# A change to a kernel

A Trainium2 kernel in Tile for eight cores. Each change is traced through the code before it is run; then its result is given, and at the end why.

## The inputs

From the reference program:

~~~python
D_MODEL = 1024
BATCH = 1
SEQ = 256
DEPTH = 2
N_EVEN = (DEPTH + 1) // 2
N_ODD = DEPTH // 2
NORM_EPS = 1e-5
SSD_HEADS = 16
SSD_HEAD_DIM = 64
SSD_INNER = SSD_HEADS * SSD_HEAD_DIM
SSD_GROUPS = 2
SSD_STATE = 128
SSD_CONV = 4
SSD_CHUNK = 128
SSD_CONV_DIM = SSD_INNER + 2 * SSD_GROUPS * SSD_STATE
DT_MIN = 1e-3
DT_MAX = 1e-1
MOBA_HEADS = 8
MOBA_HEAD_DIM = 128
MOBA_INNER = MOBA_HEADS * MOBA_HEAD_DIM
MOBA_BLOCK = 256
MOBA_TOPK = 3
MOBA_QCHUNK = 32
Z_END = SSD_INNER
XBC_END = Z_END + SSD_CONV_DIM
DT_END = XBC_END + SSD_HEADS
Q_END = DT_END + MOBA_INNER
K_END = Q_END + MOBA_INNER
V_END = K_END + MOBA_INNER
EVEN_IN = V_END + MOBA_INNER
EVEN_MIX = SSD_INNER + MOBA_INNER
DIL_HEADS = 16
DIL_HEAD_DIM = 128
DIL_INNER = DIL_HEADS * DIL_HEAD_DIM
DIL_PATTERNS = ((128, 1), (512, 4), (2048, 16))
DIL_QBLOCK = 128
ODD_IN = 4 * DIL_INNER
kernel_name = 'hybrid_ssd_moba_dilated'
_drawn_inputs = setup_float32
def setup_float32(seed: int = 0) -> dict:
    key = jax.random.key(0)
    ks = jax.random.split(key, 16)
    f32 = jnp.float32
    def nrm(k, shape, scale):
        return jax.random.normal(k, shape, f32) * scale
    x = nrm(ks[0], (BATCH, SEQ, D_MODEL), 1.0)
    even_norm = 1.0 + nrm(ks[1], (N_EVEN, D_MODEL), 0.02)
    even_w_in = nrm(ks[2], (N_EVEN, D_MODEL, EVEN_IN), D_MODEL ** -0.5)
    ssd_conv_w = nrm(ks[3], (N_EVEN, SSD_CONV, SSD_CONV_DIM), SSD_CONV ** -0.5)
    ssd_conv_b = nrm(ks[4], (N_EVEN, SSD_CONV_DIM), 0.02)
    dt0 = jnp.exp(jax.random.uniform(ks[5], (N_EVEN, SSD_HEADS), f32, math.log(DT_MIN), math.log(DT_MAX)))
    ssd_dt_bias = dt0 + jnp.log(-jnp.expm1(-dt0))
    ssd_a_log = jnp.log(jax.random.uniform(ks[6], (N_EVEN, SSD_HEADS), f32, 1.0, 16.0))
    ssd_d = 1.0 + nrm(ks[7], (N_EVEN, SSD_HEADS), 0.02)
    ssd_norm = 1.0 + nrm(ks[8], (N_EVEN, SSD_INNER), 0.02)
    even_w_out = nrm(ks[9], (N_EVEN, EVEN_MIX, D_MODEL), EVEN_MIX ** -0.5)
    odd_norm = 1.0 + nrm(ks[10], (N_ODD, D_MODEL), 0.02)
    odd_w_in = nrm(ks[11], (N_ODD, D_MODEL, ODD_IN), D_MODEL ** -0.5)
    odd_w_out = nrm(ks[12], (N_ODD, DIL_INNER, D_MODEL), DIL_INNER ** -0.5)
    final_norm = 1.0 + nrm(ks[13], (D_MODEL,), 0.02)
    return {'x': x, 'even_norm': even_norm, 'even_w_in': even_w_in, 'ssd_conv_w': ssd_conv_w,
            'ssd_conv_b': ssd_conv_b, 'ssd_dt_bias': ssd_dt_bias, 'ssd_a_log': ssd_a_log,
            'ssd_d': ssd_d, 'ssd_norm': ssd_norm, 'even_w_out': even_w_out,
            'odd_norm': odd_norm, 'odd_w_in': odd_w_in, 'odd_w_out': odd_w_out,
            'final_norm': final_norm}
def setup_float32(seed=0):
    import zlib
    import numpy as np
    out = dict(_drawn_inputs(seed))
    spreads = {}
    factors = {'even_norm': 2.849,
     'ssd_conv_b': 3.601,
     'ssd_d': 24.595,
     'ssd_norm': 5.301,
     'odd_norm': 8.0,
     'final_norm': 7.501}
    for name, (base, spread) in spreads.items():
        noise = np.random.default_rng([zlib.crc32(name.encode()), seed]).standard_normal(out[name].shape)
        drawn = base * np.exp(spread * noise) if base else spread * noise
        out[name] = jnp.asarray(drawn.astype(out[name].dtype))
    for name, factor in factors.items():
        out[name] = (out[name] * factor).astype(out[name].dtype)
    return out
def setup_inputs():
    return {k: jnp.asarray(v).astype(jnp.bfloat16) for k, v in setup_float32(0).items()}
~~~

## The kernel

This version passes the check below.

~~~python
import math
from contextlib import ExitStack
import numpy as np
import concourse.bass as bass
from concourse import mybir
F32 = mybir.dt.float32
F16 = mybir.dt.float16
BF16 = mybir.dt.bfloat16
ACT = mybir.ActivationFunctionType
OP = mybir.AluOpType
AX = mybir.AxisListType
GROUPS = [list(range(8))]
NEG = -1.0e30
KORD = tuple(range(8))
EPS = 1e-5
US = 2.0**-10
def input_shard_spec():
    eight = ("core_a", "core_b", "hbm")
    return {
        "even_w_out": (None, None, eight),
        "odd_w_out": (None, None, eight),
        "odd_norm": (None, eight),
        "final_norm": (eight,),
        "ssd_norm": (None, eight),
        "ssd_dt_bias": (None, eight),
        "ssd_a_log": (None, eight),
        "ssd_d": (None, eight),
    }
def _tables():
    i = np.arange(128)
    q = i[:, None]
    k = i[None, :]
    def logc(d):
        c = ((d >= 0) & (d <= 128)).astype(np.float64)
        c = c + ((d >= 0) & (d % 4 == 0)) + ((d >= 0) & (d % 16 == 0))
        with np.errstate(divide="ignore"):
            return np.where(c > 0, np.log(np.maximum(c, 1e-9)), NEG)
    dil = np.concatenate([logc(q - k), logc(q + 128 - k), logc(q - k)], 1)
    sel = np.zeros((8, 2))
    sel[:4, 0] = 1.0
    sel[4:, 1] = 1.0
    dil = np.where(dil > NEG, dil * 128.0**0.5, NEG)
    return dil.astype(np.float32), sel.astype(np.float32)
def kernel(tc, ins, outs):
    nc = tc.nc
    out = outs[0]
    dil_np, sel_np = _tables()
    dil_d = nc.inline_tensor(dil_np, name="dil_table")
    sel_d = nc.inline_tensor(sel_np, name="sel_table")
    sb = tc.sbuf_pool(name="sb", bufs=1)
    ps = tc.psum_pool(name="ps", bufs=1)
    with sb as sb, ps as ps, tc.manual_schedule(), ExitStack() as es:
        def S(shape, dt, name):
            return sb.tile(shape, dt, name=name, tag=name)
        def P(shape, dt, name, tag, bufs=2):
            return ps.tile(shape, dt, name=name, tag=tag, bufs={"tr": 2, "pj": 3, "mi": 1, "at": 2}[tag])
        x_sb = S([128, 2, 1024], BF16, "x_sb")
        xd = ins["x"][0].rearrange("(t p) c -> p t c", p=128)
        nc.sync.dma_start(out=x_sb[:, 0, :], in_=xd[:, 0, :])
        g0r = S([8, 128], BF16, "g0r")
        nc.scalar.dma_start(out=g0r[:], in_=ins["even_norm"][0].rearrange("(t p) -> t p", p=128))
        nc.scalar.dma_start(out=x_sb[:, 1, :], in_=xd[:, 1, :])
        nc.scalar.preload_act_table_set("natural_log_exp_and_others")
        hb = S([128, 3, 2], BF16, "hb")
        nc.scalar.dma_start(out=hb[:, 0, :], in_=ins["ssd_dt_bias"][0:1, :].to_broadcast([128, 2]))
        nc.scalar.dma_start(out=hb[:, 1, :], in_=ins["ssd_a_log"][0:1, :].to_broadcast([128, 2]))
        idf = S([128, 128], F32, "idf")
        nc.gpsimd.memset(idf[:], 1.0)
        nc.gpsimd.affine_select(out=idf[:], in_=idf[:], compare_op=OP.is_equal, fill=0.0, base=0, pattern=[[-1, 128]], channel_multiplier=1)
        pidg = nc.gpsimd.partition_id()
        cwr = S([4, 192], BF16, "cwr")
        cb = S([1, 192], BF16, "cb")
        cwd = ins["ssd_conv_w"][0]
        cbd = ins["ssd_conv_b"]
        for dst, src in ((cwr, cwd), (cb, cbd)):
            nc.gpsimd.dma_start(out=dst[:, 128:192], in_=src[:, bass.ds(pidg * 64 + 1024, 64)])
            nc.gpsimd.dma_start(out=dst[:, 0:128], in_=src[:, bass.ds(pidg * 128, 128)])
        sel = S([8, 2], F32, "sel")
        xc = S([128, 2, 128], BF16, "xc")
        gf = S([128, 128], BF16, "gf")
        pid = nc.sync.partition_id()
        w_in = ins["even_w_in"][0].rearrange("(t p) n -> p t n", p=128)
        wdt = S([128, 8, 2], BF16, "wdt")
        W0 = {n: S([128, 8, 128], BF16, "w0" + n) for n in "xqkzvg"}
        W0["b"] = S([128, 8, 64], BF16, "w0b")
        def wcol(dst, off, a=0, b=8):
            return nc.sync.dma_start(out=dst, in_=w_in[:, a:b, bass.ds(off, dst.shape[-1])])
        wcol(W0["b"][:], pid * 64 + 2048)
        wcol(wdt[:], pid * 2 + 2560)
        wcol(W0["x"][:], pid * 128 + 1024)
        nc.sync.dma_start(out=hb[:, 2, :], in_=ins["ssd_d"][0:1, :].to_broadcast([128, 2]))
        wcol(W0["q"][:], pid * 128 + 2576)
        wcol(W0["k"][:], pid * 128 + 3600)
        wcol(W0["z"][:], pid * 128)
        idb = S([128, 128], BF16, "idb")
        nc.vector.tensor_copy(idb[:], idf[:])
        warm = S([128, 256], BF16, "warm")
        nc.vector.memset(warm[:], 0.0)
        idh = S([128, 128], F16, "idh")
        nc.vector.tensor_copy(idh[:], idf[:])
        idh64 = S([128, 128], F16, "idh64")
        nc.vector.tensor_scalar(idh64[:], idf[:], 64.0, None, op0=OP.mult)
        one16 = S([16, 128], BF16, "one16")
        nc.vector.memset(one16[:], 1.0)
        oneb = S([128, 2], BF16, "oneb")
        nc.vector.memset(oneb[:], 1.0)
        lon = S([2, 1], F32, "lon")
        nc.vector.memset(lon[:], -1.0)
        nc.vector.memset(lon[0:1, :], 0.0)
        halfb = S([1, 256], BF16, "halfb")
        nc.vector.memset(halfb[:], 0.5)
        epst = S([128, 1], F32, "epst")
        nc.vector.memset(epst[:], EPS)
        lnus = S([128, 1], F32, "lnus")
        nc.vector.memset(lnus[:], -math.log(US))
        prex = S([128, 259], F16, "prex")
        preb = S([64, 259], F16, "preb")
        for pr in (prex, preb):
            nc.vector.memset(pr[:, 0:3], 0.0)
        def keep_warm(n, tag="mi"):
            p = P([128, 256], F32, "pwarm", tag)
            for _ in range(n):
                nc.tensor.matmul(p[:], lhsT=warm[:, 0:128], rhs=warm[:], start=True, stop=True)
        wo0 = S([128, 16, 128], BF16, "wo0")
        wo0d = ins["even_w_out"][0].rearrange("(t p) c -> p t c", p=128)
        wo1 = S([128, 16, 128], BF16, "wo1")
        w1 = ins["odd_w_in"][0].rearrange("(t p) n -> p t n", p=128)
        W1 = {n: S([128, 8, 256], BF16, "w1" + n) for n in "qkvg"}
        dil = S([128, 384], F32, "dil")
        def after(load, producer):
            tc.add_manual_dep(load.ins, producer.ins.name, mybir.DependencyInfo(mybir.DependencyClass.Sync, mybir.DependencyReason.DATA), reason="let the exchange go first")
        def rsq(dst, src, n):
            nc.scalar.activation(dst, src, ACT.Ln, bias=epst[: dst.shape[0], :], scale=1.0 / n)
            nc.scalar.activation(dst, dst, ACT.Exp, scale=-0.5)
        def hilo(dst, src, scale):
            nc.vector.tensor_scalar(dst[:, 0], src, scale, None, op0=OP.mult)
            stt(dst[:, 1], src, scale, dst[:, 0], OP.mult, OP.subtract)
        def mm(out, lhsT, rhs, start=True, stop=True):
            nc.tensor.matmul(out, lhsT=lhsT, rhs=rhs, start=start, stop=stop)
        def stt(out, in0, scalar, in1, op0, op1):
            return nc.vector.scalar_tensor_tensor(out, in0, scalar, in1, op0=op0, op1=op1)
        def load1(j, dep, a=0, b=8):
            n = "qkvg"[j]
            i = nc.sync.dma_start(out=W1[n][:, a:b], in_=w1[:, a:b, bass.ds(pid * 256 + j * 2048, 256)])
            if dep is not None:
                after(i, dep)
        bca = S([64, 8, 256], F16, "bca")
        st0a = S([8, 256], F32, "st0a")
        yma = [S([128, 8, 128], F16, f"yma{t}") for t in range(2)]
        ysa = S([128, 8, 256], F16, "ysa")
        x1a = [S([128, 8, 128], F16, f"x1a{t}") for t in range(2)]
        st1a = S([16, 256], BF16, "st1a")
        yoa = [[S([128, 8, 128], BF16, f"yoa{t}{h}") for h in range(2)] for t in range(2)]
        fsa = [S([128, 8, 1], F32, f"fsa{t}") for t in range(2)]
        fa = [S([128, 8, 128], BF16, f"fa{t}") for t in range(2)]
        shared = [bca, st0a, *yma, ysa, *x1a, st1a, *yoa[0], *yoa[1], *fsa, *fa]
        col = es.enter_context(tc.collective(replica_groups=GROUPS, shared_outs=[a[:] for a in shared], sems=len(shared)))
        slot = {id(a): s for a, s in zip(shared, col.sems)}
        def bcast(dst, src, pat="R p f -> S p R f"):
            inc = col.remote_dma_broadcast_einops(dst[:], src, remote_sem=slot[id(dst)], repeat=pat)
            col.wait_inc(slot[id(dst)], inc, acquire=[dst[:]])
        tri = S([128, 256], F32, "tri")
        nc.gpsimd.memset(tri[:], 1.0)
        nc.gpsimd.affine_select(out=tri[:], in_=tri[:], compare_op=OP.is_ge, fill=0.0, base=0, pattern=[[1, 256]], channel_multiplier=-1)
        mqk = S([128, 256], F32, "mqk")
        nc.gpsimd.memset(mqk[:], 0.0)
        nc.gpsimd.affine_select(out=mqk[:], in_=mqk[:], compare_op=OP.is_ge, fill=NEG, base=128, pattern=[[-1, 256]], channel_multiplier=1)
        ssq = S([128, 2], F32, "ssq")
        junk = S([128, 2, 1024], BF16, "junk")
        rcol = S([128, 2], F32, "rcol")
        acol = S([128, 2], F32, "acol")
        pidx = nc.vector.partition_id()
        pidv = pidx // 4 * 2
        pidx = pidx * 128
        keep_warm(8)
        xt = [[P([128, 4, 128], BF16, f"xt{t}{a}", "pj" if t else "tr", 3 if t else 2) for a in range(2)] for t in range(2)]
        pg0 = P([128, 8], BF16, "pg0", "mi")
        for t in range(2):
            for c in range(8):
                nc.tensor.transpose(xt[t][c // 4][:, c % 4, :], x_sb[:, t, c * 128 : (c + 1) * 128], idb[:])
                if t == 0 and c == 3:
                    nc.tensor.transpose(pg0[:], g0r[:], idb[0:8, 0:8])
        g0f = S([128, 8], F32, "g0f")
        nc.vector.tensor_copy(g0f[:], pg0[:])
        xg = S([128, 8, 256], F16, "xg")
        for t in range(2):
            nc.scalar.activation(junk[:, t], x_sb[:, t, :], ACT.Square, accum_out=ssq[:, t : t + 1])
        for t in range(2):
            for a in range(2):
                cs, ts = slice(4 * a, 4 * a + 4), slice(t * 128, (t + 1) * 128)
                if t == 1 and a == 1:
                    for c in range(4, 8):
                        nc.scalar.activation(xg[:, c, ts], xt[t][a][:, c - 4, :], ACT.Copy, scale=g0f[:, c : c + 1])
                else:
                    nc.vector.tensor_tensor(xg[:, cs, ts], xt[t][a][:], g0f[:, cs].unsqueeze(2).to_broadcast([128, 4, 128]), op=OP.mult)
        rsq(rcol[:], ssq[:], 1024.0)
        nc.scalar.activation(acol[:], hb[:, 1, :], ACT.Exp)
        btb = S([128, 2], F32, "btb")
        nc.gpsimd.tensor_copy(btb[:], hb[:, 0, :])
        gs = S([128, 2], BF16, "gs")
        nc.sync.dma_start(out=gs[:, 0:1], in_=ins["ssd_norm"][0].rearrange("(p o) -> p o", o=1), allow_slow_non_contiguous=True)
        nc.sync.dma_start(out=gs[:, 1:2], in_=ins["odd_norm"][0].rearrange("(p o) -> p o", o=1), allow_slow_non_contiguous=True)
        nc.sync.dma_start(out=sel[:], in_=sel_d[:, :])
        pcw = P([128, 2, 4], BF16, "pcw", "mi")
        nc.tensor.transpose(pcw[0:64, 1, :], cwr[:, 128:192], idb[0:4, 0:4])
        nc.tensor.transpose(pcw[:, 0, :], cwr[:, 0:128], idb[0:4, 0:4])
        cwf = S([128, 2, 4], F32, "cwf")
        nc.vector.tensor_scalar(cwf[0:64, 1, :], pcw[0:64, 1, :], 0.5, None, op0=OP.mult)
        nc.vector.tensor_scalar(cwf[:, 0, :], pcw[:, 0, :], 0.5, None, op0=OP.mult)
        cdx = S([128, 4, 128], BF16, "cdx")
        cdb = S([64, 4, 64], BF16, "cdb")
        rhl = S([128, 2, 2], F16, "rhl")
        hilo(rhl, rcol[:], 2.0**7)
        for i in range(4):
            nc.gpsimd.tensor_scalar(cdx[:, i, :], idb[:], cwf[:, 0, i : i + 1], None, op0=OP.mult)
        for i in range(2):
            nc.vector.tensor_scalar(cdb[:, i, :], idb[0:64, 0:64], cwf[0:64, 1, i : i + 1], None, op0=OP.mult)
        for i in range(2, 4):
            nc.scalar.activation(cdb[:, i, :], idb[0:64, 0:64], ACT.Copy, scale=cwf[0:64, 1, i : i + 1])
        def projT(n, tag="pj", ks=(0, 8)):
            m = W0[n].shape[-1]
            p = P([m, 256], F32, "p0" + n, tag) if ks[0] == 0 else pp[n]
            for k in KORD[ks[0] : ks[1]]:
                mm(p[:], W0[n][:, k, :], xg[:, k, :], k == KORD[0], k == KORD[-1])
            return p
        pp = {"b": P([64, 256], F32, "p0b", "pj")}
        pdt = P([128, 2, 2], F32, "pdt", "at")
        for t in range(2):
            for k in KORD:
                mm(pp["b"][:, t * 128 : (t + 1) * 128], W0["b"][:, k, :], xg[:, k, t * 128 : (t + 1) * 128], k == KORD[0], k == KORD[-1])
            for k in KORD:
                mm(pdt[:, t, :], xg[:, k, t * 128 : (t + 1) * 128], wdt[:, k, :], k == KORD[0], k == KORD[-1])
        dtv = S([128, 2, 2], F32, "dtv")
        for t in range(2):
            stt(dtv[:, t, :], pdt[:, t, :], rcol[:, t : t + 1], btb[:], OP.mult, OP.add)
        dabs = S([128, 2, 2], F32, "dabs")
        nc.scalar.activation(dabs[:], dtv[:], ACT.Abs)
        nc.scalar.activation(dabs[:], dabs[:], ACT.Exp, scale=-1.0)
        nc.scalar.activation(dabs[:], dabs[:], ACT.Ln, bias=1.0)
        nc.scalar.preload_act_table_set("exp_and_others")
        pp["x"] = projT("x", "pj", (0, 3))
        rbc = S([128, 256], F32, "rbc")
        prb = P([128, 256], F32, "prb", "at")
        for t in range(2):
            for i in range(2):
                mm(prb[:, t * 128 : (t + 1) * 128], rhl[:, i, t : t + 1].to_broadcast([128, 128]), idh[:], i == 0, i == 1)
        projT("x", "pj", (3, 8))
        nc.vector.tensor_scalar(rbc[:], prb[:], 2.0**-7, None, op0=OP.mult)
        nc.vector.tensor_tensor(preb[:, 3:259], pp["b"][:], rbc[0:64, :], op=OP.mult)
        pp["q"] = projT("q", "tr", (0, 3))
        dts = S([128, 2, 2], F32, "dts")
        stt(dts[:], dtv[:], 0.0, dabs[:], OP.max, OP.add)
        acc = S([128, 2, 2], F32, "acc")
        for t in range(2):
            stt(acc[:, t, :], dts[:, t, :], -1.0, acol[:], OP.mult, OP.mult)
        def conv(name, d, pre, cbs):
            n = d.shape[0]
            pc = P([n, 256], F32, "pc" + name, "pj")
            for i in range(4):
                mm(pc[:], d[:, i, :], pre[:, i : i + 256], i == 0, False)
            mm(pc[:], cbs, halfb[:], False, True)
            return pc
        itanh = []
        def tanh(w, name):
            th = S([w.shape[0], 256], F32, "th" + name)
            itanh.append(nc.scalar.activation(th[:], w, ACT.Tanh))
            return th
        def silu(dst, w, name):
            return stt(dst, tanh(w, name)[:], 1.0, w, OP.add, OP.mult)
        pc = conv("b", cdb, preb, cb[:, 128:192])
        pdc = P([128, 2, 2], F32, "pdc", "mi")
        mm(pdc[:].rearrange("p t h -> p (t h)"), tri[:, 0:128], acc[:].rearrange("p t h -> p (t h)"), True, False)
        mm(pdc[:, 1, :], tri[:, 128:256], acc[:, 0, :], False, True)
        projT("q", "tr", (3, 8))
        nc.vector.tensor_tensor(prex[:, 3:259], pp["x"][:], rbc[:], op=OP.mult)
        bct = S([64, 256], F16, "bct")
        silu(bct[:], pc[:], "b")
        bcast(bca, bct[:])
        dcol = S([128, 1], F32, "dcol")
        for h in range(2):
            nc.gpsimd.tensor_copy(dcol[h * 64 : (h + 1) * 64, :], hb[h * 64 : (h + 1) * 64, 2, h : h + 1])
        ddiag = S([128, 128], F16, "ddiag")
        nc.gpsimd.tensor_scalar(ddiag[:], idh[:], dcol[:], None, op0=OP.mult)
        rsc = S([128, 2], F32, "rsc")
        nc.gpsimd.tensor_scalar(rsc[:], rcol[:], -(128.0 ** -0.5), None, op0=OP.mult)
        gsu = S([128, 1], F32, "gsu")
        nc.gpsimd.tensor_scalar(gsu[:], gs[:, 0:1], US, None, op0=OP.mult)
        gsf = S([128, 1], F32, "gsf")
        nc.gpsimd.tensor_copy(gsf[:], gs[:, 1:2])
        wcol(W0["g"][:, 0:4], pid * 128 + 5648, 0, 4)
        after(wcol(W0["g"][:, 4:8], pid * 128 + 5648, 4, 8), itanh[0])
        wcol(W0["v"][:], pid * 128 + 4624)
        nc.sync.dma_start(out=wo0[:, 0:8, :], in_=wo0d[:, 0:8, :])
        nc.sync.dma_start(out=wo0[:, 8:16, :], in_=wo0d[:, 8:16, :])
        load1(0, None, 0, 2)
        qT = S([128, 256], F16, "qT")
        nc.scalar.copy(qT[:], pp["q"][:])
        dac = S([128, 2, 2], F32, "dac")
        nc.vector.tensor_copy(dac[:], pdc[:])
        dhl = S([128, 2, 2, 2], F16, "dhl")
        hilo(dhl, dac[:], 2.0**-6)
        nc.vector.tensor_copy(xc[:], x_sb[:, :, bass.ds(pidx, 128)])
        xsT = S([128, 256], F16, "xsT")
        pc = conv("x", cdx, prex, cb[:, 0:128])
        silu(xsT[:], pc[:], "x")
        pb = P([128, 2, 256], F32, "pda", "at")
        for h in range(2):
            for t in range(2):
                for i in range(2):
                    mm(pb[:, h, t * 128 : (t + 1) * 128], dhl[:, i, t, h : h + 1].to_broadcast([128, 128]), idh64[:], i == 0, i == 1)
        ee = []
        for h in range(2):
            sg = S([128, 384], F32, f"seg{h}")
            e = S([128, 384], F16, f"ee{h}")
            nc.scalar.activation(sg[:, 0:256], pb[:, h, :], ACT.Relu, bias=dac[:, 0, h : h + 1], scale=-1.0)
            nc.scalar.activation(sg[:, 256:384], pb[:, h, 128:256], ACT.Relu, bias=dac[:, 1, h : h + 1], scale=-1.0)
            nc.scalar.activation(e[:], sg[:], ACT.Exp, scale=-1.0)
            ee.append(e)
        xdt = S([128, 4, 64], F16, "xdt")
        dts64 = S([128, 2, 2], F32, "dts64")
        nc.vector.tensor_scalar(dts64[:], dts[:], 2.0**6, None, op0=OP.mult)
        pp["z"] = projT("z")
        ptx = P([128, 2, 128], F16, "ptx", "tr")
        for t in range(2):
            nc.tensor.transpose(ptx[:, t, :], xsT[:, t * 128 : (t + 1) * 128], idh[:])
        bcs = S([64, 2, 2, 256], F16, "bcs")
        for j in range(2):
            nc.vector.tensor_copy(bcs[:, j], bca[:, bass.ds(pidv + 4 * j, 2), :])
        zw = S([128, 256], F32, "zw")
        stt(zw[:], pp["z"][:], 0.5, rbc[:], OP.mult, OP.mult)
        thz = tanh(zw[:], "z")
        nc.vector.tensor_tensor(xdt[:], ptx[:].rearrange("p t (h d) -> p (t h) d", h=2), dts64[:].rearrange("p t h -> p (t h)").unsqueeze(2).to_broadcast([128, 4, 64]), op=OP.mult)
        psc = P([128, 384], F32, "psc", "at")
        for a, b, q0 in ((0, 256, 0), (256, 384, 128)):
            for i in range(2):
                mm(psc[:, a:b], bcs[:, 0, i, q0 : q0 + 128], bcs[:, 1, i, q0:256], i == 0, i == 1)
        pp["k"] = projT("k")
        scb = S([128, 384], F16, "scb")
        stt(scb[:, 0:256], psc[:, 0:256], 2.0**-6, tri[:], OP.mult, OP.mult)
        stt(scb[:, 256:384], psc[:, 256:384], 2.0**-6, tri[:, 0:128], OP.mult, OP.mult)
        mts = []
        for h in range(2):
            mt = S([128, 384], F16, f"mt{h}")
            nc.vector.tensor_tensor(mt[:], ee[h][:], scb[:], op=OP.mult)
            mts.append(mt)
        py = P([128, 256], F32, "py", "pj")
        mm(py[:], ddiag[:], xsT[:], True, False)
        for h in range(2):
            mm(py[h * 64 : (h + 1) * 64, :], xdt[:, h, :], mts[h][:, 0:256], False, False)
            mm(py[h * 64 : (h + 1) * 64, 128:256], xdt[:, 2 + h, :], mts[h][:, 256:384], False, True)
        nm = S([128, 2], F32, "nm")
        sm = S([128, 2], F32, "sm")
        ri = S([128, 2], F32, "ri")
        ss = S([128, 384], F32, "ss")
        pe = S([128, 384], F16, "pe")
        blocks = ((0, 128), (128, 384))
        sz = S([128, 256], F32, "sz")
        stt(sz[:], thz[:], 1.0, zw[:], OP.add, OP.mult)
        kT = S([128, 256], F16, "kT")
        nc.vector.tensor_tensor(kT[:], pp["k"][:], rbc[:], op=OP.mult)
        pp["g"] = projT("g", "pj", (0, 2))
        pS = P([128, 384], F32, "pS", "at")
        mm(pS[:, 0:128], qT[:, 0:128], kT[:, 0:128])
        mm(pS[:, 128:384], qT[:, 128:256], kT[:])
        projT("g", "pj", (2, 8))
        u = S([128, 256], F32, "u")
        nc.vector.tensor_tensor(u[:], py[:], sz[:], op=OP.mult)
        us = S([128, 256], F16, "us")
        ius = nc.scalar.activation(us[:], u[:], ACT.Copy, scale=gsu[:])
        usq = S([128, 256], BF16, "usq")
        nc.gpsimd.tensor_tensor(usq[:], u[:], u[:], op=OP.mult)
        bcast(ysa, us[:])
        for t, (a, b) in enumerate(blocks):
            nc.vector.tensor_tensor_reduce(ss[:, a:b], pS[:, a:b], mqk[:, 128:256] if t == 0 else mqk[:], scale=rsc[:, t : t + 1], scalar=3.0e38, op0=OP.add, op1=OP.min, accum_out=nm[:, t : t + 1])
            ipe = nc.scalar.activation(pe[:, a:b], ss[:, a:b], ACT.Exp, bias=nm[:, t : t + 1], scale=-1.0, accum_out=sm[:, t : t + 1])
        load1(0, ipe, 2, 7)
        gw = S([128, 256], F32, "gw")
        stt(gw[:], pp["g"][:], 0.5, rbc[:], OP.mult, OP.mult)
        pv = [P([128, 128], F32, f"pv{t}", "at") for t in range(2)]
        vt = S([128, 2, 128], F16, "vt")
        pss = P([1, 256], F32, "pss", "mi")
        pT = [P([128, 256], F16, f"pT{t}", "tr") for t in range(2)]
        st0 = S([1, 256], F32, "st0")
        for t, (a, b) in enumerate(blocks):
            nc.vector.reciprocal(ri[:, t : t + 1], sm[:, t : t + 1])
            nc.vector.tensor_scalar(pe[:, a:b], pe[:, a:b], ri[:, t : t + 1], None, op0=OP.mult)
        for t, (a, b) in enumerate(blocks):
            for k in range(8):
                mm(pv[t][:], xg[:, k, t * 128 : (t + 1) * 128], W0["v"][:, k, :], k == 0, k == 7)
                if t == 0 and k == 4:
                    mm(pss[:], oneb[:, 0:1], usq[:])
                if t == 1 and k == 3:
                    nc.tensor.transpose(pT[0][:, 0:128], pe[:, 0:128], idh[:])
            if t == 0:
                nc.scalar.copy(st0[:], pss[:])
                bcast(st0a, st0[:], "R p f -> S (R p) f")
                thg = tanh(gw[:], "g")
            nc.scalar.activation(vt[:, t, :], pv[t][:], ACT.Copy, scale=rcol[:, t : t + 1])
        pts = S([128, 384], F16, "pts")
        for a in (0, 128):
            nc.tensor.transpose(pT[1][:, a : a + 128], pe[:, 128 + a : 256 + a], idh[:])
        nc.vector.tensor_copy(pts[:, 0:128], pT[0][:, 0:128])
        sgm = S([128, 256], F32, "sgm")
        stt(sgm[:], thg[:], 1.0, gw[:], OP.add, OP.mult)
        nc.scalar.preload_act_table_set("natural_log_exp_and_others")
        po = [P([128, 128], F32, f"po{t}", "pj") for t in range(2)]
        ym = S([128, 2, 128], F16, "ym")
        mm(po[0][:], vt[:, 0, :], pts[:, 0:128], True, True)
        nc.vector.tensor_copy(pts[:, 128:384], pT[1][:])
        px1 = [P([128, 128], F32, f"px1{t}", "tr" if t else "pj") for t in range(2)]
        for t in range(2):
            mm(px1[t][:], xc[:, t, :], idb[:], True, False)
        pAB = [P([128, 2, 128], F32, f"pAB{t}", "at") for t in range(2)]
        prs = P([128, 2, 2], F32, "prs", "mi")
        def ssd_out(t, a, b):
            for r in range(a, b):
                mm(pAB[t][:, r // 4, :], ysa[:, r, t * 128 : (t + 1) * 128], wo0[:, r, :], r % 4 == 0, r % 4 == 3)
        mm(po[1][:], vt[:, 0, :], pts[:, 128:256], True, False)
        mm(po[1][:], vt[:, 1, :], pts[:, 256:384], False, True)
        for t in range(2):
            iym = nc.vector.tensor_tensor(ym[:, t, :], po[t][:], sgm[:, t * 128 : (t + 1) * 128], op=OP.mult)
            bcast(yma[t], ym[:, t, :])
        load1(0, iym, 7, 8)
        load1(1, iym, 0, 5)
        for t in range(2):
            mm(prs[:, t, :], st0a[:, t * 128 : (t + 1) * 128], sel[:])
        ssd_out(0, 0, 8)
        ssd_out(1, 0, 6)
        rg = S([128, 2, 2], F32, "rg")
        nc.scalar.activation(rg[:], prs[:], ACT.Ln, bias=epst[:], scale=1.0 / 512.0)
        nc.scalar.activation(rg[:], rg[:], ACT.Exp, bias=lnus[:], scale=-0.5)
        ta = S([128, 2, 2, 128], F16, "ta")
        x1 = S([128, 2, 128], F16, "x1")
        x1g = S([128, 2, 128], F16, "x1g")
        x1s = S([128, 2, 128], BF16, "x1s")
        st1 = S([2, 256], BF16, "st1")
        hi1 = S([2, 256], BF16, "hi1")
        ps1 = [P([2, 128], F32, f"ps1{t}", "at" if t else "mi") for t in range(2)]
        def stat(t):
            a, b = t * 128, (t + 1) * 128
            mm(ps1[t][:], oneb[:], x1s[:, t, :])
            hi = nc.vector.tensor_copy(hi1[:, a:b], ps1[t][:])
            lo = stt(st1[:, a:b], hi1[:, a:b], lon[:], ps1[t][:], OP.mult, OP.add)
            return hi, lo
        def moba_out(t, a, b):
            for r in range(a, b):
                mm(px1[t][:], wo0[:, 8 + r, :], yma[t][:, r, :], False, False)
        for t in range(2):
            nc.vector.tensor_tensor(ta[:, t], pAB[t][:], rg[:, t, :].unsqueeze(2).to_broadcast([128, 2, 128]), op=OP.mult)
            moba_out(t, 0, 8)
            for g in range(2):
                mm(px1[t][:], ta[:, t, g, :], idh[:], False, g == 1)
            if t == 0:
                ssd_out(1, 6, 8)
                nc.scalar.activation(x1g[:, t, :], px1[t][:], ACT.Copy, scale=gsf[:])
            else:
                ix1 = nc.vector.tensor_scalar(x1g[:, t, :], px1[t][:], gsf[:], None, op0=OP.mult)
            bcast(x1a[t], x1g[:, t, :])
            nc.scalar.activation(x1s[:, t, :], px1[t][:], ACT.Square)
        load1(1, ix1, 5, 8)
        stat(0)
        ihi, ist1 = stat(1)
        bcast(st1a, st1[:], "R p f -> S (R p) f")
        for t in range(2):
            nc.vector.tensor_copy(x1[:, t, :], px1[t][:])
        after(nc.sync.dma_start(out=dil[:], in_=dil_d[:, :]), ihi)
        load1(3, ist1)
        load1(2, ist1)
        after(nc.sync.dma_start(out=gf[:], in_=ins["final_norm"].rearrange("(o c) -> o c", o=1).to_broadcast([128, 128])), ist1)
        after(nc.sync.dma_start(out=wo1[:], in_=ins["odd_w_out"][0].rearrange("(t p) c -> p t c", p=128)), ist1)
        SC = 128.0 ** -0.5
        rb1 = S([128, 2, 128], F32, "rb1")
        rc1 = S([128, 2], F32, "rc1")
        qk = S([128, 2, 4, 128], F16, "qk")
        v1 = S([128, 2, 256], BF16, "v1")
        sg1 = S([128, 2, 2, 128], F32, "sg1")
        gw1 = S([128, 2, 2, 128], F32, "gw1")
        th1 = S([128, 2, 2, 128], F32, "th1")
        yo = S([128, 2, 2, 128], BF16, "yo")
        pqk, pgt, pe1, sm1, ptt, pS1, pTt, nms, sss, po1, pvt, ri1 = ({} for _ in range(12))
        def proj_q(t, h):
            p = pqk[t, h] = P([128, 2, 128], F32, f"pqk{t}{h}", "tr" if t * h else "pj")
            for k in range(8):
                mm(p[:, 0, :], W1["q"][:, k, h * 128 : (h + 1) * 128], x1a[t][:, k, :], k == 0, k == 7)
        def proj_k(t, h):
            p = pqk[t, h]
            for k in range(8):
                mm(p[:, 1, :], W1["k"][:, k, h * 128 : (h + 1) * 128], x1a[t][:, k, :], k == 0, k == 7)
        def stats1():
            p = P([128, 256], F32, "prs1", "mi")
            mm(p[:], one16[:], st1a[:])
            rsq(rb1[:].rearrange("p t q -> p (t q)"), p[:], 1024.0)
        def stats1c():
            pc = P([128, 2], F32, "prc1", "at")
            for t in range(2):
                mm(pc[:, t : t + 1], st1a[:, t * 128 : (t + 1) * 128], one16[:, 0:1])
            rsq(rc1[:], pc[:], 1024.0)
        def evac_qk(t, h):
            nc.vector.tensor_tensor(qk[:, t, 2 * h : 2 * h + 2, :], pqk[t, h][:], rb1[:, t, :].unsqueeze(1).to_broadcast([128, 2, 128]), op=OP.mult)
        def proj_v(t, hs=(0, 1), ks=(0, 8)):
            for h in hs:
                if ks[0] == 0:
                    pvt[t, h] = P([128, 128], F32, f"pv1{t}{h}", "mi" if h else "tr")
                for k in range(*ks):
                    mm(pvt[t, h][:], x1a[t][:, k, :], W1["v"][:, k, h * 128 : (h + 1) * 128], k == 0, k == 7)
        def evac_v(t, h, eng):
            dst = v1[:, t, h * 128 : (h + 1) * 128]
            if eng is nc.vector:
                eng.tensor_scalar(dst, pvt[t, h][:], rc1[:, t : t + 1], None, op0=OP.mult)
            else:
                eng.activation(dst, pvt[t, h][:], ACT.Copy, scale=rc1[:, t : t + 1])
        def proj_g(t, h):
            if t:
                p = pgt[t, h] = P([128, 1, 128], F32, f"pg1{t}{h}", "pj" if h else "tr")
            elif h == 0:
                p = pgt[t] = P([128, 2, 128], F32, f"pg1{t}", "pj")
            else:
                p = pgt[t]
            for k in range(8):
                mm(p[:, 0 if t else h, :], W1["g"][:, k, h * 128 : (h + 1) * 128], x1a[t][:, k, :], k == 0, k == 7)
        def gate_w(t, h=None):
            p, a, b = (pgt[t], 0, 2) if h is None else (pgt[t, h], h, h + 1)
            stt(gw1[:, t, a:b], p[:], 0.5, rb1[:, t, :].unsqueeze(1).to_broadcast([128, b - a, 128]), OP.mult, OP.mult)
        def gate_t(t, a=0, b=2):
            nc.scalar.activation(th1[:, t, a:b], gw1[:, t, a:b], ACT.Tanh)
        def gate2(t, a=0, b=2):
            stt(sg1[:, t, a:b], th1[:, t, a:b], 1.0, gw1[:, t, a:b], OP.add, OP.mult)
        def scores(t, h):
            n = 128 * (t + 1)
            p = pS1[t, h] = P([128, n], F32, f"pS1{t}{h}", ("mi" if h == 0 else "tr") if t else "at")
            for kt in range(t + 1):
                mm(p[:, kt * 128 : (kt + 1) * 128], qk[:, t, 2 * h, :], qk[:, kt, 2 * h + 1, :])
        def smax(t, h):
            n = 128 * (t + 1)
            nms[t, h] = S([128, 1], F32, f"nm1{t}{h}")
            sss[t, h] = S([128, n], F32, f"ss1{t}{h}")
            mask = dil[:, 0:128] if t == 0 else dil[:, 128:384]
            nc.vector.tensor_tensor_reduce(sss[t, h][:], pS1[t, h][:], mask, scale=-SC, scalar=3.0e38, op0=OP.add, op1=OP.min, accum_out=nms[t, h][:])
        def sexp(t, h):
            sm1[t, h] = S([128, 1], F32, f"sm1{t}{h}")
            e = pe1[t, h] = S([128, 128 * (t + 1)], BF16, f"pe1{t}{h}")
            nc.scalar.activation(e[:], sss[t, h][:], ACT.Exp, bias=nms[t, h][:], scale=-1.0, accum_out=sm1[t, h][:])
        def soft(t, h):
            smax(t, h)
            sexp(t, h)
        def inv(t, h):
            ri1[t, h] = S([128, 1], F32, f"ri1{t}{h}")
            nc.vector.reciprocal(ri1[t, h][:], sm1[t, h][:])
        def scale(t, h):
            nc.vector.tensor_scalar(pe1[t, h][:], pe1[t, h][:], ri1[t, h][:], None, op0=OP.mult)
        def norm(t, h):
            inv(t, h)
            scale(t, h)
        def ptrans(t, h, tag):
            p = P([128, t + 1, 128], BF16, f"pT1{t}{h}", tag)
            o = ptt[t, h] = S([128, t + 1, 128], BF16, f"pt1{t}{h}")
            for kt in range(t + 1):
                nc.tensor.transpose(p[:, kt, :], pe1[t, h][:, kt * 128 : (kt + 1) * 128], idb[:])
            pTt[t, h] = p
        def pcopy(t, h):
            nc.scalar.copy(ptt[t, h][:], pTt[t, h][:])
        def pvals(t, h):
            p = P([128, 128], F32, f"po1{t}{h}", "pj")
            for kt in range(t + 1):
                mm(p[:], v1[:, kt, h * 128 : (h + 1) * 128], ptt[t, h][:, kt, :], kt == 0, kt == t)
            po1[t, h] = p
        def outs1(t, h):
            nc.vector.tensor_tensor(yo[:, t, h], po1[t, h][:], sg1[:, t, h], op=OP.mult)
            bcast(yoa[t][h], yo[:, t, h])
        proj_q(0, 0)
        proj_q(0, 1)
        proj_q(1, 0)
        stats1()
        stats1c()
        nc.scalar.preload_act_table_set("exp_and_others")
        proj_q(1, 1)
        proj_k(0, 0)
        evac_qk(0, 0)
        proj_k(0, 1)
        evac_qk(0, 1)
        proj_k(1, 0)
        scores(0, 0)
        scores(0, 1)
        smax(0, 0)
        smax(0, 1)
        sexp(0, 0)
        sexp(0, 1)
        proj_k(1, 1)
        evac_qk(1, 0)
        evac_qk(1, 1)
        proj_g(0, 0)
        norm(0, 0)
        scores(1, 0)
        smax(1, 0)
        sexp(1, 0)
        norm(0, 1)
        proj_g(0, 1)
        scores(1, 1)
        ptrans(0, 0, "at")
        proj_v(0, (0,))
        ptrans(0, 1, "at")
        gate_w(0)
        pcopy(0, 0)
        gate_t(0)
        pcopy(0, 1)
        smax(1, 1)
        proj_v(0, (1,))
        evac_v(0, 0, nc.vector)
        evac_v(0, 1, nc.scalar)
        sexp(1, 1)
        norm(1, 0)
        gate2(0)
        proj_g(1, 0)
        pvals(0, 0)
        pvals(0, 1)
        gate_w(1, 0)
        outs1(0, 0)
        outs1(0, 1)
        ptrans(1, 0, "at")
        pcopy(1, 0)
        gate_t(1, 0, 1)
        proj_v(1, (0,))
        evac_v(1, 0, nc.scalar)
        inv(1, 1)
        scale(1, 1)
        gate2(1, 0, 1)
        proj_g(1, 1)
        gate_w(1, 1)
        proj_v(1, (1,), (0, 4))
        pvals(1, 0)
        outs1(1, 0)
        gate_t(1, 1, 2)
        proj_v(1, (1,), (4, 8))
        evac_v(1, 1, nc.scalar)
        ptrans(1, 1, "at")
        nc.vector.tensor_copy(ptt[1, 1][:], pTt[1, 1][:])
        gate2(1, 1, 2)
        pvals(1, 1)
        outs1(1, 1)
        nc.scalar.preload_act_table_set("natural_log_exp_and_others")
        od = out[0].rearrange("(t p) c -> p t c", p=128)
        rf = S([128, 2], F32, "rf")
        ot = S([128, 2, 8, 128], BF16, "ot")
        fins = [S([128, 1], F32, f"fins{t}") for t in range(2)]
        fin = [S([128, 128], BF16, f"fin{t}") for t in range(2)]
        def out1(t, between=None):
            px2 = P([128, 128], F32, f"px2{t}", "tr")
            mm(px2[:], x1[:, t, :], idh[:], True, False)
            for h in range(2):
                for r in range(8):
                    mm(px2[:], yoa[t][h][:, r, :], wo1[:, 2 * r + h, :], False, h == 1 and r == 7)
            if between:
                between()
            j2 = S([128, 128], BF16, f"j2{t}")
            nc.scalar.activation(j2[:], px2[:], ACT.Square, accum_out=fins[t][:])
            bcast(fsa[t], fins[t][:])
            nc.vector.tensor_tensor(fin[t][:], px2[:], gf[:], op=OP.mult)
            bcast(fa[t], fin[t][:])
        def total(t):
            nc.vector.reduce_sum(rf[:, t : t + 1], fsa[t][:].rearrange("p r o -> p o r"), axis=AX.X)
        def factor(t):
            rsq(rf[:, t : t + 1], rf[:, t : t + 1], 1024.0)
        def store(t):
            nc.vector.tensor_scalar(ot[:, t, 0:7], fa[t][:, 0:7, :], rf[:, t : t + 1], None, op0=OP.mult)
            nc.scalar.activation(ot[:, t, 7:8], fa[t][:, 7:8, :], ACT.Copy, scale=rf[:, t : t + 1])
            nc.sync.dma_start(out=od[:, t, :], in_=ot[:, t].rearrange("p r c -> p (r c)"))
        out1(0)
        out1(1, lambda: total(0))
        factor(0)
        store(0)
        total(1)
        factor(1)
        store(1)
~~~

## The check

Each version is built for the chip and then run in the instruction-level simulator with its race detector on. The run must end, and the outputs must be finite and agree with the reference within bounds. A version can fail by a data race, a semaphore race, a deadlock, NaN or inf, wrong values, a read of memory that it has not written, or a refusal by the build. The simulator fills memory that was never written with NaN and refuses most reads of bytes that still belong to an earlier tile. Tile gives a tile its slot at its first write; tiles of one tag take their slots in the order in which the code first writes them, while other ready work may be reordered; a deadlock over slots is found when the kernel is built.

## Change 1, to the kernel above

~~~diff
--- before.py
+++ after.py
@@ -314,7 +314,8 @@
             e = S([128, 384], F16, f"ee{h}")
             nc.scalar.activation(sg[:, 0:256], pb[:, h, :], ACT.Relu, bias=dac[:, 0, h : h + 1], scale=-1.0)
             nc.scalar.activation(sg[:, 256:384], pb[:, h, 128:256], ACT.Relu, bias=dac[:, 1, h : h + 1], scale=-1.0)
-            nc.scalar.activation(e[:], sg[:], ACT.Exp, scale=-1.0)
+            if h == 0:
+                nc.scalar.activation(e[:], sg[:], ACT.Exp, scale=-1.0)
             ee.append(e)
         xdt = S([128, 4, 64], F16, "xdt")
         dts64 = S([128, 2, 2], F32, "dts64")
@@ -329,6 +330,9 @@
         zw = S([128, 256], F32, "zw")
         stt(zw[:], pp["z"][:], 0.5, rbc[:], OP.mult, OP.mult)
         thz = tanh(zw[:], "z")
+        nc.scalar.activation(ee[1][:], sg[:], ACT.Exp, scale=-1.0)
+        sz = S([128, 256], F32, "sz")
+        nc.gpsimd.scalar_tensor_tensor(sz[:], thz[:], 1.0, zw[:], OP.add, OP.mult)
         nc.vector.tensor_tensor(xdt[:], ptx[:].rearrange("p t (h d) -> p (t h) d", h=2), dts64[:].rearrange("p t h -> p (t h)").unsqueeze(2).to_broadcast([128, 4, 64]), op=OP.mult)
         psc = P([128, 384], F32, "psc", "at")
         for a, b, q0 in ((0, 256, 0), (256, 384, 128)):
@@ -354,8 +358,6 @@
         ss = S([128, 384], F32, "ss")
         pe = S([128, 384], F16, "pe")
         blocks = ((0, 128), (128, 384))
-        sz = S([128, 256], F32, "sz")
-        stt(sz[:], thz[:], 1.0, zw[:], OP.add, OP.mult)
         kT = S([128, 256], F16, "kT")
         nc.vector.tensor_tensor(kT[:], pp["k"][:], rbc[:], op=OP.mult)
         pp["g"] = projT("g", "pj", (0, 2))
~~~

### Trace

1. The hunks in order.
   - Hunk 1 issues the `Exp` into `e` only for `h == 0`. Tile `ee1` is still created and appended, but not yet written.
   - Hunk 2, after `thz = tanh(zw[:], "z")`, adds an ACT `Exp` from `sg` into `ee[1]`. It then creates `sz` and computes it on GpSimd, both before the `xdt` product.
   - Hunk 3 removes the later creation of `sz` and its VectorE `stt`. No PSUM tag, semaphore or shape changes.

2. Which tile does `sg` name at the moved `Exp`? The loop binds `sg = S([128, 384], F32, f"seg{h}")`. Trip 0 gives `seg0` and trip 1 gives `seg1`, so after the loop it is `seg1`. Between the loop and the new line come `xdt`, `dts64`, `ptx`, `bcs`, `zw` and `thz`, and none rebinds `sg`. The helper `tanh` uses the local name `th`. The source is therefore the right head's tile.

3. Is `seg1` full? Trip 1 writes columns 0:256 from `pb[:, 1, :]` and 256:384 from `pb[:, 1, 128:256]`, together all 384. Both are ACT instructions ahead of the `Exp`, and the dependency is tracked by tile accesses. The values are outputs of `Relu`, so exp(-value) lies in [0, 1] and fits fp16.

4. `ee[1]` and its first reader. The list holds `ee0` at trip 0 and `ee1` at trip 1. The first read is `nc.vector.tensor_tensor(mt[:], ee[h][:], scb[:], op=OP.mult)`, traced well after the new `Exp`. For h = 0 it reads `ee0`, written in the loop; for h = 1 it reads `ee1`, written by the moved line. Each has its own tag, so a later first write takes no slot from another tile.

5. Could the delay form a wait cycle? ACT now runs Relu, Relu, Exp for head 0, Relu, Relu for head 1, `Tanh` of z, then Exp for head 1. `Tanh` waits on `zw` (VectorE), behind the two `bcs` copies, which wait on `bca`. That broadcast was issued from `bct` before these ACT instructions. `zw` also needs `pp["z"]` from TensorE. TensorE reaches z after the `pb` matmuls and takes a "pj" slot whose previous users have readers issued earlier. None of these needs `ee1`. VectorE meets `ee1` only at `mt1`, after `zw`. The chain runs one way.

6. PSUM slots of tag "at", 2 buffers. First writes run `pdt`, `prb`, `pda`, `psc`, `pS`. `psc` takes the slot of `prb`, already read by `rbc`. `pS` takes that of `pda`, whose last readers are the four Relus, which did not move. The moved `Exp` reads SBUF only, so bank lifetimes stay as they were.

7. ACT tables. `exp_and_others` is preloaded before this region, and the next preload, `natural_log_exp_and_others`, comes after `thg`. Exp and Tanh both belong to the active set, as the Trainium skill's "ScalarE: Activation LUTs" page lists them. The new order requires no other set.

8. The GpSimd operand rules. `thz` is `thz` tile [128, 256] F32 from `S`, `zw` and `sz` are F32 [128, 256] in SBUF, and 1.0 is an immediate. Nothing lies in PSUM, which the "PSUM — Partial Sum Buffer" page would forbid. Is `scalar_tensor_tensor` available on GpSimd? The printed kernel uses `tensor_scalar` and `tensor_tensor` there, and the Trainium skill does not say whether this combined form is refused. No printed line shows a refusal; this remains the open point.

9. Value and ordering of `sz`. The formula stays (thz + 1) * zw. `zw` is written by VectorE and `thz` by ACT; both writes precede in trace order, so cross-engine waits are generated. `sz` is read by `nc.vector.tensor_tensor(u[:], py[:], sz[:], op=OP.mult)`, far below. Neither `zw` nor `thz` is overwritten later, which leaves no write-after-read exposure.

10. GpSimd neighbours. Before it stand `gsu` and `gsf`; after it comes `usq`, which reads `u`. `u` needs `sz`, which is earlier on the same queue, and `py`. Even if broadcasts occupy this queue, the `bca` one is issued before `sz` and the `ysa` one after. Thus `sz` blocks nothing that it depends on. Contention with VectorE's shared port costs only time.

11. The removed `stt` carried VectorE waits on `thz`. Later VectorE work does not read `thz`, and `u` now waits on GpSimd instead. SBUF size is unchanged.

12. Weighing: no certain fault was found. The riskiest new access is the GpSimd write of `sz`, closed by its tracked read in the `u` product; the remaining risk is a build refusal of that instruction. The forecast is a pass.

Verdict before the run: it passes the check (chance of passing: 82 in 100).

### Result

The version was refused by the build.

~~~text
ValueError: I-444: Engine Pool is invalid for TensorScalarPtr instruction. Must be DVE. A scalar_tensor_tensor runs only on the Vector engine (DVE), and the compiler refuses the program. Use nc.vector.scalar_tensor_tensor
~~~

## Trying a fix

The message says that engine Pool is invalid for a `TensorScalarPtr` instruction, here a `scalar_tensor_tensor`, which only DVE runs. The added line `nc.gpsimd.scalar_tensor_tensor(sz[:], thz[:], 1.0, zw[:], OP.add, OP.mult)` sets it off; step 8 had left exactly this question open. Every other such call goes through the helper `stt`, which issues on `nc.vector`, so no second place needs mending. The delayed `Exp` into `ee[1]` has no part in the refusal. A repair has to form (thz + 1) * zw from instructions that Pool accepts. The kernel already uses two there: `tensor_scalar` with one immediate, as for `gsu`, and `tensor_tensor` with `OP.mult`, as for `usq`. Returning to `nc.vector`, as the message suggests, would also build, but would undo the move of this product to GpSimd.

~~~diff
--- before.py
+++ after.py
@@ -333,5 +333,6 @@
         nc.scalar.activation(ee[1][:], sg[:], ACT.Exp, scale=-1.0)
         sz = S([128, 256], F32, "sz")
-        nc.gpsimd.scalar_tensor_tensor(sz[:], thz[:], 1.0, zw[:], OP.add, OP.mult)
+        nc.gpsimd.tensor_scalar(sz[:], thz[:], 1.0, None, op0=OP.add)
+        nc.gpsimd.tensor_tensor(sz[:], sz[:], zw[:], op=OP.mult)
         nc.vector.tensor_tensor(xdt[:], ptx[:].rearrange("p t (h d) -> p (t h) d", h=2), dts64[:].rearrange("p t h -> p (t h)").unsqueeze(2).to_broadcast([128, 4, 64]), op=OP.mult)
         psc = P([128, 384], F32, "psc", "at")
~~~

Both forms already run on GpSimd in the passing kernel, and all operands are F32 tiles of [128, 256] in SBUF. The first line fills `sz` with thz + 1, and the second multiplies it in place by `zw`, element for element, as the `affine_select` on `idf` also works in place. No tile or PSUM slot is added. The remaining risk is a fault in the moved `Exp` or in the Pool order that the refusal hid; the order looks free of cycles. Chance of passing: 91 in 100.

The patched version passed the check.

The run confirms that the refusal is gone and that the split product gives values within bounds; the patched version was not run on a chip. The patch cures the fault for the check. It keeps both moves, the delayed `Exp` and `sz` on GpSimd, and gives up only the single combined instruction, now two on one queue. The printed code shows no other place to mend.

## Why change 1 failed

An engine accepts only certain instruction forms, whatever its operands are. The build holds the rule that keeps a `scalar_tensor_tensor` on the Vector engine, and its message states it. Before the change the product was issued through `stt`, which returns `nc.vector.scalar_tensor_tensor(...)`, and that helper kept it within the rule. The two simpler forms on GpSimd were within it too, as the passing run shows.

On a chip. The build refuses this version, so no program exists and nothing reaches a chip.

The trace in hindsight. Step 8 went wrong. It asked whether the combined form is available on GpSimd, found `tensor_scalar` and `tensor_tensor` there, noted that no printed line shows a refusal, and left it as "the open point". Step 12 then forecast a pass over that open point, and named the GpSimd write of `sz` as the riskiest access, closed by its tracked read, although a tracked read says nothing of whether the engine takes the instruction.

The printed code gave a hint, not a proof. The kernel puts `tensor_scalar`, `tensor_tensor`, `tensor_copy`, `memset` and `affine_select` on `nc.gpsimd`, while `def stt` is tied to `nc.vector` and serves every `scalar_tensor_tensor`. The changed line was the first such call to leave that helper. The certainty comes from the build's rule, which no line of the kernel states.

The tracing in steps 2 to 4 holds, and the patched version keeps the moved `Exp`. One gap in step 5: TensorE's z projection also follows `conv("x", ...)`, whose inputs step 5 did not list. They do not depend on `ee1` either.

To carry over. When a change moves an instruction to another engine, check that this engine accepts that instruction form before tracing its data; a `scalar_tensor_tensor` on `nc.gpsimd` is refused even when its SBUF operands and dtypes are fine.
